# A change to a kernel

A Trainium2 kernel in raw Bass. Each change is traced through the code before it is run; then its result is given, and at the end why.

## The inputs

From the reference program:

~~~python
D_MODEL = 2048
BATCH = 1
SEQ = 256
DEPTH = 1
EPS = 1e-6
ROPE_THETA = 10000.0
Q_BLOCK = 128
MLA_HEADS = 8
MLA_Q_RANK = 768
MLA_KV_RANK = 512
MLA_NOPE = 128
MLA_ROPE = 64
MLA_V = 128
MLA_QK = MLA_NOPE + MLA_ROPE
DIFF_HEADS = 8
DIFF_HD = 64
DIFF_VD = 2 * DIFF_HD
PEER_HEADS = 8
PEER_NKEYS = 128
PEER_EXPERTS = PEER_NKEYS * PEER_NKEYS
PEER_QDIM = 256
PEER_HALF = PEER_QDIM // 2
PEER_TOPK = 16
PEER_CHUNK = 128
OFF_CQ = 0
OFF_CKV = OFF_CQ + MLA_Q_RANK
OFF_KR = OFF_CKV + MLA_KV_RANK
OFF_DQ = OFF_KR + MLA_ROPE
OFF_DK = OFF_DQ + DIFF_HEADS * 2 * DIFF_HD
OFF_DV = OFF_DK + DIFF_HEADS * 2 * DIFF_HD
OFF_GATE = OFF_DV + DIFF_HEADS * DIFF_VD
IN_COLS = OFF_GATE + 2 * D_MODEL
DEPTH_2 = 2
RET_HEADS = 4
RET_HEAD_DIM = D_MODEL // 2 // RET_HEADS
RET_WIDTH = RET_HEADS * RET_HEAD_DIM
CONV_WIDTH = D_MODEL - RET_WIDTH
CONV_K = 3
RET_CHUNK = 128
EVEN_IN = 4 * RET_WIDTH + 4 * CONV_WIDTH
ATTN_HEAD_DIM = 64
ATTN_Q_HEADS = D_MODEL // ATTN_HEAD_DIM
WINDOW = 128
def setup_inputs(seed=0):
    out = dict(first_inputs(seed))
    for name, value in second_inputs(seed + 1).items():
        if name != "x":
            out[name + "_2"] = value
    return out
def setup_inputs(seed=0):
    import zlib
    import numpy as np
    out = dict(_drawn_inputs(seed))
    spreads = {}
    factors = {'b_gate': 4.206,
     'g_cq': 5.305,
     'g_ckv': 3.95,
     'od_norm_w_2': 8.0,
     'od_q_norm_w_2': 8.0,
     'od_k_norm_w_2': 8.0,
     'od_sinks_2': 56.242}
    for name, (base, spread) in spreads.items():
        noise = np.random.default_rng([zlib.crc32(name.encode()), seed]).standard_normal(out[name].shape)
        drawn = base * np.exp(spread * noise) if base else spread * noise
        out[name] = __import__('jax').numpy.asarray(drawn.astype(out[name].dtype))
    for name, factor in factors.items():
        out[name] = (out[name] * factor).astype(out[name].dtype)
    return out
~~~

## The kernel

This version passes the check below. Parts that the changes do not touch are left out, as marked.

~~~python
from contextlib import ExitStack
import concourse.bass as bass
from concourse import mybir
import numpy as np
P = 128
T = 256
D = 2048
F32, F32R, U32 = mybir.dt.float32, mybir.dt.float32r, mybir.dt.uint32
ALU, ACT, AX = mybir.AluOpType, mybir.ActivationFunctionType, mybir.AxisListType
EPS = 1e-6
RAW_SLOTS = 4
SPLIT_SLOTS = 2
BLOCK = 1024
W = 512
# ... lines 15 to 46 left out
G_H1, G_H2, G_E, G_H4, G_F = range(0, 80, 16)
# ... lines 48 to 51 left out
LATE = {"merged": {2: 6, 3: 7}, "h2": {1: 6, 2: 7}, "even": {3: 2, 4: 3}, "h4": {1: 6, 2: 7}, "o3": {3: 6, 4: 7}}
# ... lines 53 to 56 left out
FIRST_CHUNK = {}
_n = 0
for _name, _ in STREAM:
    FIRST_CHUNK[_name] = _n
# ... lines 61 to 64 left out
    def next(self, k=1):
        self.n += k
        return self.n
def build(nc, a, out, x2_dram, gates_dram):
    with ExitStack() as ctx:
        def sb(name, cols, dt=F32):
            return ctx.enter_context(nc.sbuf_tensor(name, [P, cols], dt))
        def sem(name):
            return ctx.enter_context(nc.semaphore(name))
# ... lines 74 to 80 left out
        ident = sb("ident", P)
# ... lines 82 to 88 left out
        zero, gain_rows = u_low_t[1][:, 0:P], u_low_t[1][:, P:2 * P]
# ... lines 90 to 92 left out
        eps = sb("eps", 1)
        ss = sb("ss", 2)
        root = sb("root", 16)
# ... lines 96 to 104 left out
        gain = sb("gain", 80)
# ... lines 106 to 117 left out
        X = at(0, 2, D)
# ... lines 119 to 169 left out
        X3 = at(0, 2, D)
        P2 = at(16, 2, 8192)
# ... lines 172 to 179 left out
        O2 = at(107, 2, 1024)
# ... lines 181 to 185 left out
        P3 = at(16, 2, 4608)
# ... lines 187 to 197 left out
        RT3 = sb("rt3", 72)
        RS3 = sb("rs3", 72)
        ss3, rt3, rs3 = [v[:, :].rearrange("p (t n) -> p t n", t=2) for v in (SS3, RT3, RS3)]
        O3 = at(98, 2, D)
        JUNK3 = at(52, 2, W)
        bank = [ctx.enter_context(nc.psum_tensor(f"bank{b}", [P, 512], F32)) for b in range(8)]
        x_in = [sem(f"x_in{q}") for q in range(4)]
        gains_turned = sem("gains_turned")
        gains_ready = sem("gains_ready")
        squared = sem("squared")
        x3_in = sem("x3_in")
        u_sum = sem("u_sum")
        raw_loaded = [sem(f"raw_loaded{s}") for s in range(RAW_SLOTS)]
# ... lines 211 to 213 left out
        chunk_out = sem("chunk_out")
# ... lines 215 to 217 left out
        side = [sem(f"side{k}") for k in range(12)]
# ... lines 219 to 223 left out
        region_free = sem("region_free")
        act_in = sem("act_in")
        act_out = sem("act_out")
        x2_saved = sem("x2_saved")
        out_saved = sem("out_saved")
# ... lines 229 to 250 left out
        ret_o = sem("ret_o")
        ret_out = sem("ret_out")
# ... lines 253 to 258 stand in the diff
            return 1 if n == 0 else 1 + (n - 1) // GATE_SLOTS
        block = ctx.enter_context(nc.Block())
        @block.sync
        def _(sp):
            def load(name, b, i, per):
                g = FIRST[name] + b
                width = a[name].shape[2]
                if i is None:
                    if g >= RAW_SLOTS:
                        sp.wait_ge(lo_ready, 2 * (g - RAW_SLOTS + 1))
                    src = a[name][b]
                else:
                    sp.wait_ge(lo_ready, i * (2 * per) + 2 * (g - RAW_SLOTS + 1))
                    src = a[name][i * per + b]
                sp.dma_start(raw[g % RAW_SLOTS][:, 0:width], src).then_inc(raw_loaded[g % RAW_SLOTS], 16)
            def load_oin(b):
                g = FIRST["w_oin"] + b
                nb = GEMMS["w_oin"][1]
                sp.wait_ge(lo_ready, 2 * (g - RAW_SLOTS + 1))
                sp.dma_start(raw[g % RAW_SLOTS][:, :], a["w_oin"][OIN_ORDER[b // nb] * nb + b % nb])\
                  .then_inc(raw_loaded[g % RAW_SLOTS], 16)
            def load_eout(b):
                g = FIRST["w_eout"] + b
                nb = GEMMS["w_eout"][1]
# ... lines 283 to 293 stand in the diff
                if name == "w_oin":
                    for b in range(n):
                        load_oin(b)
                    continue
                if name == "w_eout":
# ... lines 299 to 304 stand in the diff
                if n > head:
# ... lines 306 to 311 stand in the diff
                gp.dma_start(dst, src).then_inc(side[k], 16)
            def row(name, dst, k, lo_=0, n=None):
                v = a[name]
                n = v.shape[1] if n is None else n
# ... lines 316 to 323 stand in the diff
            load(CAUSAL, a["causal"], 1)
            row("g_subln", SUBLN, 1)
            row("lambda_qk", LQ, 1)
            gp.memset(zero, 0.0).then_inc(zero_ready, 1)
            gp.wait_ge(zero_ready, 1)
            gp.wait_ge(block_used, 2 * 12)
# ... lines 330 to 332 left out
            for c in range(16):
                gp.wait_ge(block_used, 2 * (24 + 6 * c))
                cells = gates_dram[4 * c:4 * c + 4].rearrange("a p c -> (a p c)").rearrange("(p s q) -> p s q", p=P, q=P)
                gp.dma_start(cells, zero.unsqueeze(1).to_broadcast([P, 16, P])).then_inc(gates_zeroed, 16)
            gp.wait_ge(region_free, freed.next())
            load(X2, a["x"].rearrange("(t p) d -> p t d", p=P), 3)
            gp.wait_ge(region_free, freed.next())
            gp.dma_start(x2_dram.rearrange("(t p) d -> p t d", p=P), X2).then_inc(x2_saved, 16)
            load(KEYS, a["keys"], 4)
            load(iota16[:, :], a["iota"][:, 0:16], 4)
            gp.wait_ge(gates_zeroed, 16 * 16)
            cells = gates_dram.rearrange("a p (c one) -> (a p c) one", one=1)
            for h in range(H):
                if h:
                    gp.wait_ge(scattered, 16 * 2 * TOPK * h)
                gp.wait_ge(routed, h // 2 + 1)
# ... lines 349 to 353 left out
            gp.wait_ge(scattered, 16 * 2 * TOPK * H)
            tiles = gates_dram.rearrange("a p c -> (a p c)").rearrange("(j p t) -> p j t", j=N_EXPERT_TILES, p=P)
            for n in range(N_EXPERT_TILES // GATE_GROUP):
                if n == 1:
                    gp.wait_ge(block_used, 2 * FIRST["w_v"])
                if n > GATE_SLOTS:
                    gp.wait_ge(gated, GATE_GROUP * (n - GATE_SLOTS + 1))
                gp.dma_start(GATE_IN[gate_slot(n)], tiles[:, GATE_GROUP * n:GATE_GROUP * n + GATE_GROUP])\
                  .then_inc(gates_in[gate_slot(n)], 16)
            gp.wait_ge(x2_saved, 16)
            gp.wait_ge(block_used, 2 * (FIRST["w_v"] + 2 * 97))
            load(H2, x2_dram.rearrange("(t p) d -> p t d", p=P), 5)
            gp.wait_ge(block_used, 2 * (FIRST["w_v"] + 2 * 105))
# ... lines 367 to 369 left out
            gp.wait_ge(block_used, 2 * FIRST["w_ein"])
            row("g_final", G_FINAL, 7)
            load(CONVW, a["convw"], 6)
            gp.wait_ge(region_free, freed.next())
            row("q_norm", QN, 9)
            row("k_norm", KN, 9)
            row("sinks", SINKS, 9)
# ... lines 377 to 386 stand in the diff
                        v=[KV[:, t, h * 256 + 128:h * 256 + 256] for t in range(2)],
                        o=[O1[:, t, h * 128:h * 128 + 128] for t in range(2)], add=False, vd=128, sink=None,
                        norm=None)
        def diff_unit(u):
            h, w = u // 2, u % 2
            r = slice(64 * w, 64 * w + 64)
# ... lines 393 to 437 left out
        def pairs(name):
            v = TURNS[name]
            return [v[k:k + 2] for k in range(0, len(v), 2)]
        @block.tensor
        def _(pe):
            turns = Count()
            ready = Count()
# ... lines 445 to 453 left out
            def gemm_chunk(name, c, i, body, width=W, beside=None, slot=0, first_wait=None, feed=None):
# ... lines 455 to 460 left out
                for q in range(nb):
# ... lines 462 to 467 left out
                    for kk in range(2):
# ... lines 469 to 475 left out
                        for t in range(2):
                            acc = bank[2 * (g % 2) + t][:, 0:width]
# ... lines 478 to 504 left out
            def gemm(name, head=0, tail=0, beside=None, first_wait=None, feed=None):
                n, nb = GEMMS[name]
                loops = (n - head - tail) // 2 if n >= 8 else 0
                for c in range(head):
                    gemm_chunk(name, c, None, 0, first_wait=first_wait if c == 0 else None, feed=feed if c == 0 else None)
                if loops:
                    with pe.Fori(0, loops) as i:
                        for c in range(2):
                            gemm_chunk(name, head + c, i, 2)
                for c in range(head + 2 * loops, n):
                    slot = (c - (n - tail)) * nb
                    gemm_chunk(name, c, None, 0, W, beside if slot >= 0 else None, slot,
                               first_wait if c == 0 else None, feed if c == 0 else None)
# ... lines 518 to 551 left out
            def attention(k):
                scores, turn_probs, values = attention_steps(k)
                n = len(ATT[k]["units"])
                for step in range(n + 3):
                    if step == 2:
                        pe.wait_ge(chunk_out, FIRST_CHUNK["w_oa"])
# ... lines 558 to 563 left out
                    if step in (5, 7, 9):
                        turn_oa(step // 2 - 2)
            def turn_oa(j):
# ... lines 567 to 578 stand in the diff
                if slot == 16:
                    pe.wait_ge(tm_ready, ready.next())
                if 16 <= slot < 24:
                    turn_pair(pairs("diff")[slot - 16])
# ... lines 583 to 592 left out
                if slot == 60:
                    pe.wait_ge(tm_ready, ready.next())
# ... lines 595 to 599 left out
            def beside_ukv(slot):
                if slot == 5:
                    pe.wait_ge(tm_ready, ready.next())
                if slot >= 5:
                    turn_pair(pairs("ob")[slot - 5])
            gemm("w_uq", first_wait=turned_from(first_lat))
            gemm("w_ukv", tail=4, beside=beside_ukv, first_wait=turned_from(first_lat + 3))
            first_ob = turns.n - 3
            turn_pair(pairs("ob")[3])
            def beside_ob(slot):
                if slot == 4:
                    pe.wait_ge(tm_ready, ready.next())
                if 4 <= slot < 15:
                    turn_pair(pairs("mla")[slot - 4])
            gemm("w_ob", tail=4, beside=beside_ob, first_wait=turned_from(first_ob))
            pe.wait_ge(chunk_out, FIRST_CHUNK["w_oa"] - 1)
# ... lines 616 to 621 left out
            def beside_oa(slot):
# ... lines 623 to 705 left out
            def expert_v(j, i, first, last):
                for q in range(2):
# ... lines 708 to 716 left out
                    for t in range(2):
# ... lines 718 to 720 left out
                        for n in range(2):
                            acc = bank[4 * t + 2 * q + n][:, :]
# ... lines 723 to 757 left out
            def beside_ein(slot):
# ... lines 759 to 772 left out
                if slot == 78:
                    pe.wait_ge(tm_ready, ready.next())
                if slot >= 78:
                    turn_pair(pairs("even")[slot - 78])
            gemm("w_ein", head=2, tail=10, beside=beside_ein, first_wait=turned_from(turns.n),
                 feed=feeder("h3", x3_there))
            first_even = turns.n - 2
            def even_there(j):
                if j == 2:
                    pe.wait_ge(tm_ready, ready.next())
# ... lines 783 to 787 left out
            def x4_there(j):
                pe.wait_ge(chunk_out, FIRST_CHUNK["w_eout"] + j // 2 + 1)
            def beside_eout(slot):
# ... lines 791 to 793 left out
            gemm("w_eout", tail=4, beside=beside_eout, first_wait=even_parts, feed=late_feeder("even", even_there))
# ... lines 795 to 797 left out
            def turn_qk(pair):
                n = qk_turns.next()
                if n > 1:
                    pe.wait_ge(qk_taken, n - 1)
                for k, tile in enumerate(pair):
                    for t in range(2):
# ... lines 804 to 813 stand in the diff
                        pe.wait_ge(tm_ready, ready.next())
                    turn_qk(pairs("swa")[2 * g + part - 4])
# ... lines 816 to 824 left out
                if 65 <= slot < 71:
                    if slot % 2 == 1:
                        pe.wait_ge(tm_ready, ready.next())
                    turn_pair(pairs("o3")[slot - 65])
            gemm("w_oin", tail=9, beside=beside_oin, first_wait=turned_from(first_h4), feed=late_feeder("h4", x4_there))
            first_o3 = turns.n - 6
            def o3_there(j):
                if j == 6:
                    pe.wait_ge(tm_ready, ready.next())
            gemm("w_oout", first_wait=turned_from(first_o3), feed=late_feeder("o3", o3_there))
        @block.scalar
        def _(act):
# ... lines 837 to 840 left out
            gives = Count()
            def done(ins):
                ins.then_inc(act_step, 1)
                act.wait_ge(act_step, steps.next())
# ... lines 845 to 860 left out
            def gemm(name, head=0, tail=0, beside=None, beside_head=None, feed=None):
                n, nb = GEMMS[name]
                width = 640 if name == "w_narrow" else BLOCK
                loops = (n - head - tail) // 2 if n >= 8 else 0
                b0 = FIRST[name] + 1
                if feed is not None:
                    feed(-1)
                def plain(q):
                    split(b0 + q, width=width if q < n * nb - 1 else BLOCK, parts=1 if width < BLOCK and q < n * nb - 1 else 2)
                    if feed is not None and q < nb:
                        feed(q)
                for q in range(head * nb):
                    plain(q)
                    if beside_head is not None:
                        beside_head(q)
                if loops:
                    with act.Fori(0, loops) as i:
                        for q in range(2 * nb):
                            split(b0 + head * nb + q, i, 2 * nb)
                for q in range((head + 2 * loops) * nb, n * nb):
                    plain(q)
                    if beside is not None and q >= (n - tail) * nb:
                        beside(q - (n - tail) * nb)
            def gain_pair(name, g, j):
                n = turns.next()
                act.wait_ge(turned, n)
                for e in range(2):
                    k = 2 * home(name, j) + e
                    ins = act.activation(xt_hi[:, k], bank[4 + n % 2][:, e * T:e * T + T], ACT.Copy,
                                         scale=gain[:, g + 2 * j + e:g + 2 * j + e + 1])
                ins.then_inc(turn_hi, 1)
            def plain_pair(name, j):
                n = turns.next()
                act.wait_ge(turned, n)
                k = 2 * home(name, j)
                act.activation(xt_hi[:, k:k + 2], bank[4 + n % 2][:, :].rearrange("p (k t) -> p k t", t=T), ACT.Copy)\
                   .then_inc(turn_hi, 1)
            def whole(give):
                def feed(q):
                    for j in range(0 if q < 0 else min(8, LEAD + q), min(8, LEAD + q + 1)):
                        give(j)
                return feed
            def late(name, give):
                def feed(q):
                    if q in LATE[name]:
                        give(LATE[name][q])
                return feed
# ... lines 908 to 913 left out
            def norm(src, n):
                for t in range(2):
# ... lines 916 to 918 left out
                    act.sem_inc(norm_root, 1)
            def group_root(src, dst, n):
                act.wait_ge(norm_in, norms.next())
                act.activation(dst, src, ACT.Sqrt, bias=eps[:, 0:1], scale=1.0 / n).then_inc(norm_root, 1)
            def attention_steps(k):
# ... lines 924 to 933 left out
                def take(u):
                    act.wait_ge(s["turned"], u + 1)
                    if u >= 2:
                        act.wait_ge(s["pv"], u - 1)
                    src = bank[A["turn_banks"][u % len(A["turn_banks"])]]
                    act.activation(A["PT"][u % 2], src[:, 0:384], ACT.Copy).then_inc(s["taken"], 1)
                return exp, take
            def attention(k):
                exp, take = attention_steps(k)
                n = len(ATT[k]["units"])
                for step in range(n + 2):
                    if step < n:
                        exp(step)
                    if step >= 2:
                        take(step - 2)
                    if step in (6, 8):
                        plain_pair("w_oa", step // 2 - 3)
# ... lines 951 to 974 stand in the diff
                    act.wait_ge(act_in, gives.next())
                    act.activation(lam[:, 2:4], lam[:, 0:2], ACT.Exp).then_inc(act_out, 1)
# ... lines 977 to 993 left out
            def beside_uq(slot):
                if slot == 0:
                    act.wait_ge(act_in, gives.next())
                if slot < 8:
                    v = GATES[:, slot // 4, 1024 * (slot % 4):1024 * (slot % 4) + 1024]
                    ins = act.activation(v, v, ACT.Sigmoid)
                    if slot == 7:
                        ins.then_inc(act_out, 1)
# ... lines 1002 to 1006 left out
            def beside_oa(slot):
# ... lines 1008 to 1018 left out
            def square_x2(c):
                act.wait_ge(chunk_out, FIRST_CHUNK["w_out"] + c + 1)
# ... lines 1021 to 1027 left out
            def beside_qp(slot):
# ... lines 1029 to 1032 left out
                if slot in (15, 23, 31, 39):
                    c = slot // 8 - 1
                    for t in range(2):
                        act.wait_ge(score_mm, 2 * c + t + 1)
                        act.activation(SCORES[:, 16 * t + 4 * c:16 * t + 4 * c + 4].rearrange("p a b -> p (a b)"),
                                       bank[QP_BANKS[c % 2][t]][:, :], ACT.Copy, scale=rs_h2[:, t:t + 1])\
                           .then_inc(score_out, 1)
                for g in range(4):
                    if slot == route_slot(g, ROUTE_ASK) + 2:
# ... lines 1042 to 1047 stand in the diff
            def take_low(j, i=None):
                b = FIRST["w_u"] + 2 * j + 2
                act.wait_ge(block_used, 2 * b if i is None else i * 8 + 2 * b)
                if j >= 2 or i is not None:
                    act.wait_ge(added, j - 1 if i is None else i * 2 + (j - 1))
                act.activation(u_low[j % 2], bank[6 + (FIRST_CHUNK["w_u"] + j) % 2][:, T:2 * T], ACT.Copy)\
                   .then_inc(low_out, 1)
            def gelu(j, i=None):
                g = GALL[:, j] if i is None else GALL[:, bass.ds(i * 2 + j, 1)].rearrange("p a t -> p (a t)")
                act.wait_ge(added, j + 1 if i is None else i * 2 + (j + 1))
                act.activation(g, g, ACT.Gelu_apprx_tanh).then_inc(chunk_out, 1)
# ... lines 1059 to 1075 left out
            def high_weights(j, i):
# ... lines 1077 to 1085 left out
                act.activation(w_hi[j % 2][:, :], src, ACT.Copy).then_inc(whi_ready, 1)
# ... lines 1087 to 1102 left out
            def silu(v, n):
                act.wait_ge(chunk_out, n + 1)
                act.activation(v, v, ACT.Silu).then_inc(act_out, 1)
            def beside_ein(slot):
# ... lines 1107 to 1115 left out
                if 73 <= slot < 77:
                    j = slot - 73
                    act.wait_ge(conv_ready, 2 * j + 2)
                    act.wait_ge(block_used, 2 * (FIRST["w_ein"] + 120 + j + 1))
                    act.activation(xt_hi[:, 2 * j:2 * j + 2], T2[:, 8 + 2 * j:10 + 2 * j], ACT.Copy).then_inc(conv_hi, 1)
                if slot == 79:
                    plain_pair("w_eout", 4)
            def head_ein(slot):
# ... lines 1124 to 1127 left out
                if slot == 11:
                    group_root(ss[:, 0:2], root[:, 0:2], D)
                if slot in (15, 16):
                    if slot == 15:
                        act.wait_ge(act_in, gives.next())
                    square(X3[:, slot - 15], JUNK_E[:, slot - 15], ssq[:, slot - 7:slot - 6])
                if slot == 19:
# ... lines 1135 to 1142 stand in the diff
                    square(X3[:, t, c * W:c * W + W], JUNK3[:, t], ssq[:, 4 * t + c:4 * t + c + 1])
            def beside_eout(slot):
                if slot in (9, 17, 25):
# ... lines 1146 to 1152 stand in the diff
                    take(slot - 27)
                if 0 <= slot - 25 < AH:
                    exp(slot - 25)
# ... lines 1156 to 1159 left out
                if slot == 8:
                    act.wait_ge(chunk_out, FIRST_CHUNK["w_oin"] + 1)
                    for t in range(2):
                        act.activation(SQ3[:, t, 0:256], P3[:, t, 2048:2304], ACT.Square).then_inc(sq_ready, 1)
                if slot == 10:
                    group_root(ss3[:, :, 32:36], rt3[:, :, 32:36], AD)
                g, part = divmod(slot - 16, 8)
                if 0 <= g < AKV and part == 0:
                    act.wait_ge(chunk_out, FIRST_CHUNK["w_oin"] + g + 2)
                    for t in range(2):
                        act.activation(SQ3[:, t], P3[:, t, 512 * g:512 * g + 512], ACT.Square).then_inc(sq_ready, 1)
                if 0 <= g < AKV and part == 2:
                    group_root(ss3[:, :, 8 * g:8 * g + 8], rt3[:, :, 8 * g:8 * g + 8], AD)
                if slot in (61, 62, 66):
                    c = {61: 5, 62: 6, 66: 7}[slot]
                    silu(P3[:, :, 512 * c:512 * c + 512], FIRST_CHUNK["w_oin"] + c)
# ... lines 1176 to 1183 stand in the diff
            turns = Count()
            roots = Count()
            gives = Count()
            def done(ins):
                ins.then_inc(dve_step, 1)
                dve.wait_ge(dve_step, steps.next())
            def split(b, i=None, per=0, width=BLOCK, parts=2):
# ... lines 1191 to 1193 left out
                for part in range(parts):
                    there = 2 * b + (2 // parts) * (part + 1)
                    dve.wait_ge(hi_ready, there if i is None else i * (2 * per) + there)
# ... lines 1197 to 1203 stand in the diff
                width = 640 if name == "w_narrow" else BLOCK
                loops = (n - head - tail) // 2 if n >= 8 else 0
                def chunk(c, i):
                    b = FIRST[name] + 1 + c * nb
# ... lines 1208 to 1213 stand in the diff
                            beside_head(c * nb + q)
                        if c >= n - tail and i is None:
                            beside((c - (n - tail)) * nb + q)
                    if i is None:
# ... lines 1218 to 1225 stand in the diff
                if loops:
                    with dve.Fori(0, loops) as i:
                        for c in range(2):
                            chunk(head + c, i)
                for c in range(head + 2 * loops, n):
                    chunk(c, None)
# ... lines 1232 to 1235 left out
            def plain_pair(name, j):
                n = turns.next()
                dve.wait_ge(turn_hi, n_hi.next())
                k = 2 * home(name, j)
                dve.tensor_tensor(xt_lo[:, k:k + 2], bank[4 + n % 2][:, :].rearrange("p (k t) -> p k t", t=T),
                                  xt_hi[:, k:k + 2].bitcast(F32), ALU.subtract).then_inc(turn_out, 1)
            def gain_pair(name, g, j):
                n = turns.next()
                dve.wait_ge(turn_hi, n_hi.next())
                for e in range(2):
                    k = 2 * home(name, j) + e
                    ins = dve.scalar_tensor_tensor(out=xt_lo[:, k], in0=bank[4 + n % 2][:, e * T:e * T + T],
                                                   scalar=gain[:, g + 2 * j + e:g + 2 * j + e + 1],
                                                   in1=xt_hi[:, k].bitcast(F32), op0=ALU.mult, op1=ALU.subtract)
                ins.then_inc(turn_out, 1)
            def whole(give):
                def feed(q):
                    for j in range(0 if q < 0 else min(8, LEAD + q), min(8, LEAD + q + 1)):
                        give(j)
                return feed
            def late(name, give):
                def feed(q):
                    if q in LATE[name]:
                        give(LATE[name][q])
                return feed
# ... lines 1261 to 1274 left out
            def ready():
                dve.sem_inc(tm_ready, 1)
# ... lines 1277 to 1299 left out
            def attention_steps(k):
                A, s = ATT[k], att[k]
                U = A["units"]
                def mask(u):
# ... lines 1304 to 1307 left out
                    acc = bank[A["score_banks"][u % len(A["score_banks"])]]
# ... lines 1309 to 1320 left out
                def take(u):
                    dve.wait_ge(s["pv"], u + 1)
                    j = 2 * (u % 8)
                    vd, o = U[u]["vd"], U[u]["o"]
                    done(dve.reciprocal(rsum[:, j:j + 2], sums[:, j:j + 2]))
                    if U[u]["add"]:
                        done(dve.tensor_scalar(rsum[:, j:j + 2], rsum[:, j:j + 2], lam[:, 0:1], None, ALU.mult))
                    for t in range(2):
                        acc = values_at(A, u)[:, t * vd:(t + 1) * vd]
                        if U[u]["add"]:
                            ins = dve.scalar_tensor_tensor(out=o[t], in0=acc, scalar=rsum[:, j + t:j + t + 1], in1=o[t],
                                                           op0=ALU.mult, op1=ALU.add)
                        else:
                            ins = dve.tensor_scalar(o[t], acc, rsum[:, j + t:j + t + 1], None, ALU.mult)
                    ins.then_inc(s["out"], 1)
                return mask, take
            def attention(k):
                mask, take = attention_steps(k)
# ... lines 1339 to 1347 left out
            def gate(j):
                n, g = divmod(j, GATE_GROUP)
                if g == 0:
                    dve.wait_ge(gates_in[gate_slot(n)], 16 * gate_round(n))
                dve.wait_ge(chunk_out, FIRST_CHUNK["w_u"] + j + 1)
# ... lines 1353 to 1367 stand in the diff
                        ins = dve.tensor_scalar(v, v, rs_h1[:, t:t + 1], None, ALU.mult)
                    done(ins)
            def take_att(c, i, t, acc):
                dst = DD[:, t, span(c - 2, i)] if c >= 2 else CQV[:, t, 0:512] if c else CQV[:, t, 832:1344]
                return dve.tensor_scalar(dst, acc[:, :], rs_h1[:, t:t + 1], None, ALU.mult)
            gemm("w_att", take_att, head=2, beside_head=head_att)
            dve.wait_ge(side[2], SIDE_N[2])
            mul = lambda v, w: dve.tensor_tensor(v, v, w, ALU.mult)
            mask, take = attention_steps(1)
            def beside_gate(slot):
                if slot == 0:
                    dve.wait_ge(side[1], SIDE_N[1])
                    dve.wait_ge(chunk_out, FIRST_CHUNK["w_gate"])
                if slot < 12:
                    t, part = divmod(slot, 6)
# ... lines 1383 to 1395 left out
                if slot == 12:
# ... lines 1397 to 1403 left out
                    dve.sem_inc(act_in, 1)
                    dve.sem_inc(norm_in, 2)
# ... lines 1406 to 1465 left out
            dve.wait_ge(chunk_out, FIRST_CHUNK["w_ob"])
            dve.wait_ge(act_out, gives.n)
# ... lines 1468 to 1486 left out
            dve.sem_inc(region_free, 1)
            plain_pair("w_oa", 3)
            def beside_oa(slot):
                if slot in (6, 7, 10, 11, 14, 15):
                    plain_pair("w_out", 2 * (slot // 4 - 1) + slot % 4 - 2)
            def take_a(c, i, t, acc):
                s = span(c, i)
# ... lines 1494 to 1500 stand in the diff
                    gain_pair("w_out", G_H2, slot - 25)
            gemm("w_out", lambda c, i, t, acc: dve.tensor_tensor(X2[:, t, span(c, i)], acc[:, :], X2[:, t, span(c, i)],
                                                                  ALU.add),
                 tail=4, beside=beside_out, feed=late("merged", lambda j: plain_pair("w_out", j)))
            dve.wait_ge(chunk_out, FIRST_CHUNK["w_qp"])
            dve.sem_inc(region_free, 1)
            def beside_qp(slot):
# ... lines 1508 to 1515 left out
                if slot == 14:
                    dve.wait_ge(rstd_turned, 1)
                    dve.tensor_copy(rstd_row[:, :], bank[7][:, 0:T]).then_inc(rstd_taken, 1)
                c, n = slot // 8 - 1, slot % 8
                if 0 <= c < 4 and n < 4:
                    if n == 0:
                        dve.wait_ge(block_used, 2 * (FIRST["w_qp"] + 8 * (c + 1)))
                    dve.tensor_reduce(QPT[:, 4 * c + n],
                                      bank[QP_BANKS[c % 2][n]][:, :].rearrange("p (w t) -> p t w", w=2), AX.X, ALU.add).then_inc(qpt_out, 1)
                    if n == 3:
                        dve.sem_inc(chunk_out, 1)
# ... lines 1527 to 1639 left out
            def add_u(j, i=None):
                acc = bank[6 + (FIRST_CHUNK["w_u"] + j) % 2]
# ... lines 1642 to 1695 left out
            def beside_ein(slot):
# ... lines 1697 to 1699 left out
                if slot < 12:
                    t, part = divmod(slot, 6)
# ... lines 1702 to 1789 left out
                if slot == 77:
                    dve.wait_ge(act_out, gives.next())
# ... lines 1792 to 1795 left out
            def head_ein(slot):
                if slot == 0:
                    dve.wait_ge(block_used, 2 * FIRST["w_ein"])
                if slot in (0, 1):
                    add_x2(2 + slot)
                if slot == 10:
                    sum_squares(2 + 8 + 8)
                    dve.wait_ge(side[7], SIDE_N[7])
# ... lines 1804 to 1807 left out
                if slot == 13:
                    root_to(rs_f)
                    dve.sem_inc(act_in, 1)
                if slot == 18:
# ... lines 1812 to 1814 left out
                    dve.sem_inc(norm_in, 1)
# ... lines 1816 to 1822 left out
            def take_ein(c, i, t, acc):
                dst = P2[:, t, span(EVEN_ORDER[c], None)] if i is None else P2[:, t, span(c, i)]
                if c < 2 and i is None:
                    return dve.tensor_copy(dst, acc[:, :])
# ... lines 1827 to 1846 stand in the diff
            def take_qk(j):
                n = qk_turns.next()
                dve.wait_ge(qk_turned, n)
                dve.tensor_copy(T3[:, 2 * j:2 * j + 2].rearrange("p a b -> p (a b)"), bank[7][:, :]).then_inc(qk_taken, 1)
# ... lines 1851 to 1855 left out
            def beside_oin(slot):
# ... lines 1857 to 1864 left out
                if slot == 4:
                    dve.wait_ge(side[9], SIDE_N[9])
# ... lines 1867 to 1874 left out
                if slot == 9:
# ... lines 1876 to 1879 left out
                    dve.sem_inc(norm_in, 1)
# ... lines 1881 to 1887 left out
                if slot in (12, 13):
# ... lines 1889 to 1893 left out
                    done(mul(k, COSK[:, t].unsqueeze(1).to_broadcast([P, 4, 64])))
                    for w in range(2):
                        ins = dve.tensor_tensor(k3[:, :, w], k, rot, ALU.add)
# ... lines 1897 to 1904 stand in the diff
                    rot = [heads(ROT3[:, t], 8) for t in range(2)]
                    rs = rs3[:, :, 8 * g:8 * g + 8]
                    if part == 0:
                        dve.wait_ge(chunk_out, FIRST_CHUNK["w_oin"] + g + 2)
                        done(turned_half(q[0], rot[0], SINQ[:, 0], 8))
                    if part == 1:
# ... lines 1911 to 1914 left out
                        dve.sem_inc(norm_in, 1)
# ... lines 1916 to 1927 left out
                if slot in (63, 64, 68):
                    c = {63: 0, 64: 1, 68: 2}[slot]
                    dve.wait_ge(act_out, gives.next())
                    done(mul(O3[:, :, 512 * c:512 * c + 512], P3[:, :, 2560 + 512 * c:3072 + 512 * c]))
                    ready()
                if 66 <= slot < 72:
                    plain_pair("w_oout", slot - 66)
            def take_oin(c, i, t, acc):
# ... lines 1936 to 1947 stand in the diff
    return np.ascontiguousarray(v).reshape(-1, P, 2 * width)
def _chunks(blocks, order):
# ... lines 1950 to 2009 left out
~~~

## The check

Each version is built for the chip and then run in the instruction-level simulator with its race detector on. The run must end, and the outputs must be finite and agree with the reference within bounds. A version can fail by a data race, a semaphore race, a deadlock, NaN or inf, wrong values, a read of memory that it has not written, or a refusal by the build. The simulator fills memory that was never written with NaN and refuses most reads of bytes that still belong to an earlier tile.

## Change 1, to the kernel above

~~~diff
--- before.py
+++ after.py
@@ -253,6 +253,8 @@
         conv_ready = sem("conv_ready")
         conv_hi = sem("conv_hi")
         conv_lo = sem("conv_lo")
+        gain_in = sem("gain_in")
+        last_out = sem("last_out")
         def gate_slot(n):
             return 0 if n == 0 else 1 + (n - 1) % GATE_SLOTS
         def gate_round(n):
@@ -283,11 +285,17 @@
                 sp.wait_ge(lo_ready, 2 * (g - RAW_SLOTS + 1))
                 sp.dma_start(raw[g % RAW_SLOTS][:, :], a["w_eout"][b // nb * nb + (b + nb // 2) % nb])\
                   .then_inc(raw_loaded[g % RAW_SLOTS], 16)
-            def load_x(q):
-                s = slice(q * W, q * W + W)
+            def load_x(q, part=0, parts=1):
+                n = W // parts
+                s = slice(q * W + part * n, q * W + part * n + n)
                 sp.dma_start(X[:, :, s], a["x"].rearrange("(t p) d -> p t d", p=P)[:, :, s]).then_inc(x_in[q], 16)
-            load_x(0)
+            def store(c):
+                s = slice(c * W, c * W + W)
+                sp.wait_ge(chunk_out, FIRST_CHUNK["w_oout"] + c + 1)
+                sp.dma_start(out.rearrange("(t p) d -> p t d", p=P)[:, :, s], X3[:, :, s]).then_inc(out_saved, 16)
+            load_x(0, 0, 2)
             load("w_narrow", 0, None, 0)
+            load_x(0, 1, 2)
             for q in range(1, 4):
                 load_x(q)
             for name, n in STREAM:
@@ -299,6 +307,12 @@
                     for b in range(n):
                         load_eout(b)
                     continue
+                if name == "w_oout":
+                    for b in range(n):
+                        load(name, b, None, 0)
+                        if b in (14, 22, 30):
+                            store(b // 8 - 1)
+                    continue
                 head = n if n < 16 else n % RAW_SLOTS
                 for b in range(1 if name == "w_narrow" else 0, head):
                     load(name, b, None, 0)
@@ -306,6 +320,9 @@
                     with sp.Fori(0, (n - head) // RAW_SLOTS) as i:
                         for s in range(RAW_SLOTS):
                             load(name, head + s, i, RAW_SLOTS)
+            sp.wait_ge(last_out, 1)
+            sp.dma_start(out[0:P, 3 * W:4 * W], X3[:, 0, 3 * W:4 * W]).then_inc(out_saved, 16)
+            sp.wait_ge(out_saved, 16 * 5)
         @block.gpsimd
         def _(gp):
             def load(dst, src, k):
@@ -316,8 +333,6 @@
                 gp.dma_start(dst, v[:, lo_:lo_ + n].to_broadcast([P, n])).then_inc(side[k], 16)
             freed = Count()
             load(ident[:, :], a["ident"], 0)
-            for k, g in enumerate(("g_norm1", "g_norm2", "g_even", "g_odd", "g_final")):
-                load(gain_rows[16 * k:16 * k + 16, :], a[g].rearrange("o (k p) -> (o k) p", p=P), 10)
             load(iota[:, :], a["iota"], 1)
             load(COS, a["cos64"], 1)
             load(SIN, a["sin64"], 1)
@@ -377,10 +392,7 @@
             load(COS3, a["cos64"], 9)
             load(SIN3, a["sin64"], 9)
             load(BAND, a["band"], 9)
-            gp.wait_ge(region_free, freed.next())
-            gp.dma_start(out.rearrange("(t p) d -> p t d", p=P), X3).then_inc(out_saved, 16)
-            gp.wait_ge(out_saved, 16)
-        SIDE_N = {0: 16, 1: 96, 2: 48, 3: 16, 4: 32, 5: 16, 6: 64, 7: 16, 9: 96, 10: 80}
+        SIDE_N = {0: 16, 1: 96, 2: 48, 3: 16, 4: 32, 5: 16, 6: 64, 7: 16, 9: 96, 10: 64}
         def mla_unit(h):
             r = slice(64 * (h % 2), 64 * (h % 2) + 64)
             return dict(qk=[(TT[:, h], TT[:, 12 + h]), (TT[r, 8 + h // 2], TT[r, 20])],
@@ -567,12 +579,16 @@
                 pe.wait_ge(att[0]["out"], 2 * j + 2)
                 turn_pair(pairs("oa")[j])
             pe.wait_ge(side[0], SIDE_N[0])
-            pe.wait_ge(side[10], SIDE_N[10])
-            pe.transpose(bank[6][:, 0:80], gain_rows[0:80, :], ident[0:80, 0:80]).then_inc(gains_turned, 1)
+            pe.wait_ge(gain_in, 16)
+            pe.transpose(bank[6][:, 0:16], gain_rows[64:80, :], ident[64:80, 64:80]).then_inc(gains_turned, 1)
             def x_there(j):
-                if j % 2 == 0:
+                if j < 2:
+                    pe.wait_ge(x_in[0], 16 * (j + 1))
+                elif j % 2 == 0:
                     pe.wait_ge(x_in[j // 2], 16)
             gemm_chunk("w_narrow", 0, None, 0, width=320, first_wait=turned_from(turns.n), feed=feeder("h1", x_there))
+            pe.wait_ge(side[10], SIDE_N[10])
+            pe.transpose(bank[7][:, 0:64], gain_rows[0:64, :], ident[0:64, 0:64]).then_inc(gains_turned, 1)
             gemm("w_att", head=2)
             scores, turn_probs, values = attention_steps(1)
             def beside_gate(slot):
@@ -804,10 +820,10 @@
                         mm = pe.transpose(bank[7][:, k * T + t * P:k * T + t * P + P], tile[t], ident[:, :])
                 mm.then_inc(qk_turned, 1)
             def beside_oin(slot):
-                if slot in (14, 15):
-                    if slot == 14:
+                if slot in (16, 17):
+                    if slot == 16:
                         pe.wait_ge(tm_ready, ready.next())
-                    turn_qk(pairs("swa")[8 + slot - 14])
+                    turn_qk(pairs("swa")[8 + slot - 16])
                 g, part = divmod(slot - 16, 8)
                 if 0 <= g < AKV and part in (4, 5):
                     if part == 4:
@@ -951,24 +967,30 @@
                 plain_pair("w_oa", 2)
                 plain_pair("w_oa", 3)
             at_junk = JUNK
+            act.dma_start(gain_rows[64:80, :], a["g_norm1"].rearrange("o (k p) -> (o k) p", p=P)).then_inc(gain_in, 16)
+            for k, g in enumerate(("g_norm2", "g_even", "g_odd", "g_final")):
+                act.dma_start(gain_rows[16 * k:16 * k + 16, :], a[g].rearrange("o (k p) -> (o k) p", p=P))\
+                   .then_inc(side[10], 16)
             act.wait_ge(norm_in, 1)
+            done(act.activation(root[:, 0:1], eps[:, 0:1], ACT.Copy))
             split(0, width=640, parts=1)
             act.wait_ge(gains_ready, 1)
-            def beside_narrow(slot):
-                if slot == 0:
-                    for q in range(4):
-                        act.wait_ge(x_in[q], 16)
-                if slot in (2, 4):
-                    t = slot // 2 - 1
-                    if t:
+            def head_att(slot):
+                if slot in (1, 3):
+                    t = slot // 2
+                    if t == 0:
+                        act.wait_ge(x_in[0], 32)
+                        for q in range(1, 4):
+                            act.wait_ge(x_in[q], 16)
+                    else:
                         act.wait_ge(squared, 1)
                     square(X[:, t], JUNK, ss[:, t:t + 1])
-                if slot == 6:
+                if slot == 5:
                     act.wait_ge(squared, 2)
                     act.activation(root[:, 0:2], ss[:, 0:2], ACT.Sqrt, bias=eps[:, 0:1], scale=1.0 / D)\
                        .then_inc(norm_root, 1)
-            gemm("w_narrow", tail=1, beside=beside_narrow, feed=whole(lambda j: gain_pair("w_narrow", G_H1, j)))
-            gemm("w_att")
+            gemm("w_narrow", feed=whole(lambda j: gain_pair("w_narrow", G_H1, j)))
+            gemm("w_att", head=2, beside_head=head_att)
             exp, take = attention_steps(1)
             def beside_gate(slot):
                 if slot == 14:
@@ -1042,6 +1064,7 @@
                         act.wait_ge(act_in, gives.next())
                         e = EXPG.rearrange("p (t h) k -> p t h k", t=2)[:, :, 2 * g:2 * g + 2]
                         act.activation(e, e, ACT.Exp).then_inc(act_out, 1)
+            act.wait_ge(gains_ready, 2)
             gemm("w_out", tail=4, beside=beside_out, feed=late("merged", lambda j: plain_pair("w_out", j)))
             gemm("w_qp", tail=4, beside=beside_qp, feed=late("h2", lambda j: gain_pair("w_out", G_H2, j)))
             act.wait_ge(gates_zeroed, 16 * 16)
@@ -1135,8 +1158,13 @@
                     group_root(ss[:, 0:2], root[:, 0:2], D)
             gemm("w_ein", head=4, tail=10, beside=beside_ein, beside_head=head_ein,
                  feed=whole(lambda j: gain_pair("w_ein", G_E, j)))
-            plain_pair("w_eout", 5)
-            silu(P2[:, :, 3584:4096], FIRST_CHUNK["w_ein"] + 15)
+            def feed_even(q):
+                if q == -1:
+                    plain_pair("w_eout", 5)
+                if q == 0:
+                    silu(P2[:, :, 3584:4096], FIRST_CHUNK["w_ein"] + 15)
+                if q in LATE["even"]:
+                    plain_pair("w_eout", 4 + LATE["even"][q])
             def square_x4(c):
                 act.wait_ge(chunk_out, FIRST_CHUNK["w_eout"] + c + 1)
                 for t in range(2):
@@ -1146,7 +1174,7 @@
                     square_x4(slot // 8 - 1)
                 if 25 <= slot < 31:
                     gain_pair("w_oin", G_H4, slot - 25)
-            gemm("w_eout", tail=4, beside=beside_eout, feed=late("even", lambda j: plain_pair("w_eout", 4 + j)))
+            gemm("w_eout", tail=4, beside=beside_eout, feed=feed_even)
             exp, take = attention_steps(2)
             def beside_oin(slot):
                 if 0 <= slot - 27 < AH:
@@ -1176,8 +1204,14 @@
                 if 66 <= slot < 72:
                     plain_pair("w_oout", slot - 66)
             gemm("w_oin", tail=9, beside=beside_oin, feed=late("h4", lambda j: gain_pair("w_oin", G_H4, j)))
-            silu(P3[:, :, 4096:4608], FIRST_CHUNK["w_oin"] + 8)
-            gemm("w_oout", feed=late("o3", lambda j: plain_pair("w_oout", j)))
+            def feed_o3(q):
+                if q == 0:
+                    silu(P3[:, :, 4096:4608], FIRST_CHUNK["w_oin"] + 8)
+                if q in LATE["o3"]:
+                    plain_pair("w_oout", LATE["o3"][q])
+            gemm("w_oout", feed=feed_o3)
+            act.wait_ge(last_out, 2)
+            act.dma_start(out[P:2 * P, 3 * W:4 * W], X3[:, 1, 3 * W:4 * W]).then_inc(out_saved, 16)
         @block.vector
         def _(dve):
             steps = Count()
@@ -1197,7 +1231,8 @@
                     c = slice(part * width // parts, (part + 1) * width // parts)
                     dve.tensor_tensor(lo[d][:, c], raw[s][:, c], hi[d][:, c].bitcast(F32), ALU.subtract)\
                        .then_inc(lo_ready, 2 // parts)
-            def gemm(name, take, head=0, tail=0, beside=None, beside_head=None, feed=None):
+            owed = []
+            def gemm(name, take, head=0, tail=0, beside=None, beside_head=None, feed=None, spread=False):
                 n, nb = GEMMS[name]
                 if feed is not None:
                     feed(-1)
@@ -1208,6 +1243,8 @@
                     g = FIRST_CHUNK[name] + c
                     for q in range(nb):
                         split(b + q, i, 2 * nb, width if q < nb - 1 else BLOCK, 1 if width < BLOCK and q < nb - 1 else 2)
+                        while owed:
+                            owed.pop(0)()
                         if feed is not None and c == 0:
                             feed(q)
                         if c < head and beside_head is not None:
@@ -1218,8 +1255,11 @@
                         dve.wait_ge(block_used, 2 * (b + nb - 1))
                     else:
                         dve.wait_ge(block_used, i * (4 * nb) + 2 * (b + nb - 1))
-                    for t in range(2):
-                        ins = take(c, i, t, bank[2 * (g % 2) + t])
+                    ins = take(c, i, 0, bank[2 * (g % 2)])
+                    if spread:
+                        owed.append(lambda: take(c, i, 1, bank[2 * (g % 2) + 1]).then_inc(chunk_out, 1))
+                        return
+                    ins = take(c, i, 1, bank[2 * (g % 2) + 1])
                     ins.then_inc(chunk_out, 1)
                 for c in range(head):
                     chunk(c, None)
@@ -1353,15 +1393,19 @@
                 dve.tensor_tensor(GALL[:, j], GALL[:, j], GATE_IN[gate_slot(n)][:, g], ALU.mult).then_inc(gated, 1)
             done(dve.memset(eps[:, :], EPS))
             dve.sem_inc(norm_in, 1)
+            dve.wait_ge(gains_turned, 1)
+            done(dve.tensor_copy(gain[:, 0:16], bank[6][:, 0:16]))
+            dve.sem_inc(gains_ready, 1)
             split(0, width=640, parts=1)
-            dve.wait_ge(gains_turned, 1)
-            done(dve.tensor_copy(gain[:, :], bank[6][:, 0:80]))
-            done(dve.tensor_tensor(gain[:, G_E:G_E + 16], gain[:, G_E:G_E + 16], gain[:, G_F:G_F + 16], ALU.mult))
-            dve.sem_inc(gains_ready, 1)
             gemm("w_narrow", lambda c, i, t, acc: dve.tensor_copy(CQV[:, t, 512:832], acc[:, 0:320]),
                  feed=whole(lambda j: gain_pair("w_narrow", G_H1, j)))
             def head_att(slot):
-                if slot == 1:
+                if slot == 2:
+                    dve.wait_ge(gains_turned, 2)
+                    done(dve.tensor_copy(gain[:, 16:80], bank[7][:, 0:64]))
+                    done(dve.tensor_tensor(gain[:, G_E:G_E + 16], gain[:, G_E:G_E + 16], gain[:, G_F:G_F + 16], ALU.mult))
+                    dve.sem_inc(gains_ready, 1)
+                if slot == 6:
                     root_to(rs_h1)
                     for t in range(2):
                         v = CQV[:, t, 512:832]
@@ -1494,7 +1538,7 @@
                 g = GATES[:, t, s]
                 done(dve.tensor_tensor(g, acc[:, :], g, ALU.mult))
                 return dve.tensor_tensor(MERGED[:, t, s], g, GATES[:, t, D + c * W:D + c * W + W], ALU.add)
-            gemm("w_oa", take_a, tail=4, beside=beside_oa)
+            gemm("w_oa", take_a, tail=4, beside=beside_oa, spread=True)
             dve.wait_ge(side[3], SIDE_N[3])
             def beside_out(slot):
                 if 25 <= slot < 31:
@@ -1827,20 +1871,25 @@
                 return dve.tensor_scalar(dst, acc[:, :], rs_e[:, t:t + 1], None, ALU.mult)
             gemm("w_ein", take_ein, head=4, tail=10, beside=beside_ein, beside_head=head_ein,
                  feed=whole(lambda j: gain_pair("w_ein", G_E, j)))
-            plain_pair("w_eout", 5)
-            dve.wait_ge(act_out, gives.next())
-            done(mul(O2[:, :, 512:1024], P2[:, :, 3584:4096]))
-            ready()
+            def feed_even(q):
+                if q == -1:
+                    plain_pair("w_eout", 5)
+                if q == 1:
+                    dve.wait_ge(act_out, gives.next())
+                    done(mul(O2[:, :, 512:1024], P2[:, :, 3584:4096]))
+                    ready()
+                    dve.sem_inc(region_free, 1)
+                if q in LATE["even"]:
+                    plain_pair("w_eout", 4 + LATE["even"][q])
             add_x3 = lambda c, i, t, acc: dve.tensor_tensor(X3[:, t, span(c, i)], acc[:, :], X3[:, t, span(c, i)],
                                                             ALU.add)
-            dve.sem_inc(region_free, 1)
             def beside_eout(slot):
                 if 25 <= slot < 31:
                     gain_pair("w_oin", G_H4, slot - 25)
             gemm("w_eout", lambda c, i, t, acc: dve.scalar_tensor_tensor(
                 out=X3[:, t, span(c, i)], in0=X3[:, t, span(c, i)], scalar=rs_f[:, t:t + 1], in1=acc[:, :],
                 op0=ALU.mult, op1=ALU.add), tail=4, beside=beside_eout,
-                feed=late("even", lambda j: plain_pair("w_eout", 4 + j)))
+                feed=feed_even)
             mask, take = attention_steps(2)
             qk_turns = Count()
             norm3 = float(AD) ** -0.5
@@ -1897,8 +1946,8 @@
                     done(ins)
                     if slot == 13:
                         ready()
-                if slot in (16, 17):
-                    take_qk(8 + slot - 16)
+                if slot in (17, 18):
+                    take_qk(8 + slot - 17)
                 g, part = divmod(slot - 16, 8)
                 if 0 <= g < AKV:
                     q = [heads(P3[:, t, 512 * g:512 * g + 512], 8) for t in range(2)]
@@ -1936,12 +1985,21 @@
                 o = OIN_ORDER[c] * W
                 return dve.tensor_scalar(P3[:, t, o:o + W], acc[:, :], rs_h4[:, t:t + 1], None, ALU.mult)
             gemm("w_oin", take_oin, tail=9, beside=beside_oin, feed=late("h4", lambda j: gain_pair("w_oin", G_H4, j)))
-            dve.wait_ge(act_out, gives.next())
-            done(mul(O3[:, :, 1536:2048], P3[:, :, 4096:4608]))
-            ready()
-            gemm("w_oout", add_x3, feed=late("o3", lambda j: plain_pair("w_oout", j)))
+            def feed_o3(q):
+                if q == 1:
+                    dve.wait_ge(act_out, gives.next())
+                    done(mul(O3[:, :, 1536:2048], P3[:, :, 4096:4608]))
+                    ready()
+                if q in LATE["o3"]:
+                    plain_pair("w_oout", LATE["o3"][q])
+            def add_last(c, i, t, acc):
+                ins = add_x3(c, i, t, acc)
+                if c == 3 and t == 0:
+                    ins.then_inc(last_out, 1)
+                return ins
+            gemm("w_oout", add_last, feed=feed_o3)
             dve.wait_ge(chunk_out, FIRST_CHUNK["w_oout"] + 4)
-            dve.sem_inc(region_free, 1)
+            dve.sem_inc(last_out, 1)
 def _blocks(w, width=W):
     k, n = w.shape
     v = w.reshape(k // 256, 2, P, n // width, width).transpose(3, 0, 2, 1, 4)
~~~

### Trace

1. Hunks in the diff's order.
 - New semaphores `gain_in` and `last_out`.
 - SP: `load_x` gains `part/parts`. Block 0 of `X` arrives as two DMAs, both on `x_in[0]`. `store(c)` is added inside the `w_oout` stream, and the tail stores on `out_saved`.
 - GpSimd: the five gain loads and the final output store go. `SIDE_N[10]` goes from 80 to 64.
 - PE: the gain transpose splits into `bank[6]` (16 columns) and `bank[7]` (64 columns). `x_there` now waits 16, then 32. `turn_qk` moves from slots 14, 15 to 16, 17.
 - ACT: gain DMAs, a `Copy` into `root`, squares moved to `head_att`, a `gains_ready` 2 wait, `feed_even`, `feed_o3`, and a last store.
 - DVE: `owed`/`spread` in `gemm`, gain copies in two parts, `root_to` at slot 6, `feed_even`, `feed_o3`, `add_last`, and `take_qk` at slots 17, 18.

2. Split load of `X`. With `W = 512` and `parts=2`, n = 256. Part 0 covers columns 0:256 and part 1 covers 256:512. Together they fill the former block 0, in bounds.
 SP issues `load_x(0, 0, 2)`, then `load("w_narrow", 0, None, 0)`, then `load_x(0, 1, 2)`. Does anything make SP wait between the two halves? In `load`, `i is None`, and g is 0 for the first stream block, so `if g >= RAW_SLOTS` is false and no wait is emitted. Both halves are in flight together, each with `.then_inc(x_in[0], 16)`.

3. The reader of those halves is `if j < 2: pe.wait_ge(x_in[0], 16 * (j + 1))`. For j = 1 the wait is 32, the full total of both DMAs, which closes for that pair.
 For j = 0 the wait is 16 while 32 increments are outstanding. The Trainium skill, in "DMA: Bandwidth & Descriptors", states that the 16 is a count of engines finishing independently, that HWDGE completion is not FIFO per issuing engine, and that two in-flight DMAs on one semaphore can let a wait for the first pass early. For instance, 10 increments from part 0 and 6 from part 1 meet 16 while six engines' shares of part 0 are still missing. Sharing one SP queue does not order them.
 Does another wait cover pair 0? The `feeder("h1", x_there)` calls this function, and the other PE waits printed before it are on `side[0]` and `gain_in`, which concern the identity and the gains. ACT's `act.wait_ge(x_in[0], 32)` sits in `head_att`, later and on another engine. Nothing printed orders pair 0's read after the whole of part 0. The suspicion stands: a wait that increments of different DMAs can meet.

4. Gains. ACT loads `g_norm1` to `gain_rows[64:80]` on `gain_in` (16, a single DMA) and four others to rows 0:64 on `side[10]`, 4 × 16 = 64. The wait of 64 takes the whole total, so sharing there is harmless.
 `ident[64:80, 64:80]` is a 16 × 16 identity starting on partition 64 like its data, a permitted row position. `gain[:, 0:16]` gets norm1, and `gain[:, 16:80]` gets norm2, even, odd and final, matching `G_H1` to `G_F`.
 DVE copies `bank[7]` in slot 2 of `w_att`, before `chunk_out` of that chunk, and `done` waits for completion. ACT reads `gain` past column 16 only after `gains_ready` 2. Closed.

5. Root and squares. The added `Copy` reads `eps` after `norm_in` 1, which DVE gives after `done(dve.memset(eps...))`. `done` orders `root[:, 0:1]` before the later `Sqrt`.
 Squares read `X` in slots 1 and 3 after `x_in[0]` 32 and the other three waits of 16, each a total. The Sqrt in slot 5 raises `norm_root`, and DVE's `root_to` follows at slot 6. `take_att` for chunk 0 needs `rs_h1` only after slot 7, since the 2048 rows make eight blocks of 256. Closed.

6. `spread` on `w_oa`. Each `chunk` call has its own `c`, `i`, `g`, so the lambda's captures are stable. D/W gives 4 chunks, below 8, so no hardware loop encloses it.
 Could the deferred take block the PE? The next chunk uses the other bank pair. Its first DVE split precedes the owed take and is one block ahead. With two low slots that split needs at most the last block of the chunk already awaited by `block_used`. The last owed take is popped at block 0 of `w_out`, before late pairs 6 and 7 at q = 2 and 3. No cycle shows.

7. `feed_even` and `feed_o3`. ACT's silu at q = 0 precedes DVE's wait at q = 1, and `ready()` precedes the late pairs at q = 3 and 4. `region_free` still comes after the completed `O2` multiply. The PE body of `late_feeder` is left out, so its exact wait position cannot be placed. The printed producer order itself is consistent.

8. `turn_qk` in slots 16, 17 pairs with `take_qk` in 17, 18. The second turn needs one `qk_taken`, given by DVE slot 17, whose wait is met by PE slot 16. The next pairs start at slot 20. Closed.

9. Output. `store(0..2)` comes at loads 14, 22 and 30. Chunk 0 needs blocks 0 to 7, and DVE splits up to block 8, all already issued, and likewise for the others.
 For chunk 3, `add_last` raises `last_out` on t = 0, so only that increment can first meet SP's wait of 1. The second comes after `chunk_out` reached its last value, and ACT waits 2. `out_saved` receives 3 + 1 + 1 DMAs, and the wait of 80 is the total. With the GpSimd store gone, its `freed.next()` and DVE's final `region_free` go together.

10. Weighing. The gain, spread, feed and store paths close as far as printed. The one fault is at the very start: `x_in[0]` serves two unordered in-flight DMAs and the PE waits for the halfway value 16. The same hole leaves the transpose's read of `X` unordered with part 0's write, but the root is the ambiguous wait. The forecast is a semaphore race on `x_in[0]`. A pass remains possible if the detector treats one queue's DMA completions as ordered.

Verdict before the run: it fails with a semaphore race (chance of passing: 23 in 100).

### Result

The version failed with a semaphore race.

~~~text
SemaphoreRace: PE (I-1742) waits for semaphore $100 x_in0 >= 16, which can be met by SP (I-52) (incremented it to 16) and also by SP (I-54) (incremented it to 32): on hardware the wait may pass after either.
~~~

## Trying a fix

Step 3 found it: PE (I-1742) is the `j` = 0 wait for `x_in0` (semaphore $100) >= 16. SP's I-52 and I-54 are the two half loads, whose increments reach 16 and 32. The second half needs its own semaphore, in all three users.

~~~diff
--- before.py
+++ after.py
@@ -202,5 +202,5 @@
         JUNK3 = at(52, 2, W)
         bank = [ctx.enter_context(nc.psum_tensor(f"bank{b}", [P, 512], F32)) for b in range(8)]
-        x_in = [sem(f"x_in{q}") for q in range(4)]
+        x_in = [sem(f"x_in{q}") for q in range(5)]
         gains_turned = sem("gains_turned")
         gains_ready = sem("gains_ready")
@@ -289,5 +289,6 @@
                 n = W // parts
                 s = slice(q * W + part * n, q * W + part * n + n)
-                sp.dma_start(X[:, :, s], a["x"].rearrange("(t p) d -> p t d", p=P)[:, :, s]).then_inc(x_in[q], 16)
+                sp.dma_start(X[:, :, s], a["x"].rearrange("(t p) d -> p t d", p=P)[:, :, s])\
+                  .then_inc(x_in[4 if part else q], 16)
             def store(c):
                 s = slice(c * W, c * W + W)
@@ -584,5 +585,5 @@
             def x_there(j):
                 if j < 2:
-                    pe.wait_ge(x_in[0], 16 * (j + 1))
+                    pe.wait_ge(x_in[4 * j], 16)
                 elif j % 2 == 0:
                     pe.wait_ge(x_in[j // 2], 16)
@@ -980,6 +981,5 @@
                     t = slot // 2
                     if t == 0:
-                        act.wait_ge(x_in[0], 32)
-                        for q in range(1, 4):
+                        for q in range(5):
                             act.wait_ge(x_in[q], 16)
                     else:
~~~

Each of the five `x_in` semaphores now receives one DMA, so every wait of 16 is that DMA's total. PE takes `x_in[0]` for pair 0 and `x_in[4]` for pair 1, and ACT waits for all five before squaring. The patch adds one semaphore. A left-out wait on `x_in` is unlikely. The larger risk is a second fault hidden behind this one, in the `spread` takes or the feeds, which closed only as far as printed. Chance of passing: 84 in 100.

The patched version passed the check.

The pass confirms that separate semaphores for the two halves remove the ambiguity, and it showed no second fault in the `spread` takes or the feeds, which no run tested alone; the patched version was not run on a chip. It is a cure: it adds no wait between the loads, keeps PE's early start on pair 0, and gives up only one more semaphore. That no left-out line waits on `x_in` was likely, not shown.

## Why change 1 failed

Between DMAs, an increment that a wait does not count is safe only when it is ordered after that wait or after the increments that the wait counted. The second half's increments were ordered after neither. The Trainium skill's page "DMA: Bandwidth & Descriptors" gives the reason: engines finish independently. Before the change each printed load of `X` had its own `x_in[q]`, so 16 was its whole total.

A chip could be harmed too: pair 0's transposes may read columns of `X` that have not landed, and the skill page reports stale reads of this kind on trn2. This kernel on a chip: not run.

The trace in hindsight. The forecast was right, and step 3 decided it: its example of 10 and 6 increments does make 16 with six engines of the first half outstanding.

The result settles the doubt left in step 10, whether the detector treats one queue's completions as ordered: it did not for these two loads. Step 10's unordered read of `X` is the same fault, and the patched version has neither form.

Step 7 left the wait position in `late_feeder` open because its body is left out. Step 3 also relied on `feeder`, whose body is not printed. The failing run says little about steps 4 to 9, but the patched version, which keeps those parts except ACT's waits on `x_in` in step 5, passed in the simulator.

To carry over. When several DMAs raise one semaphore, as after a change that splits one DMA, check every wait on it: a wait below the full total is safe only where the increments that it does not count are ordered after it or after the increments that it counts. Otherwise give the piece that is needed early its own semaphore, or order the later DMAs behind it.
